# A change to a kernel

A Trainium2 kernel in raw Bass. Each change is traced through the code before it is run; then its result is given, and at the end why.

## The inputs

From the reference program:

~~~python
D_MODEL = 1024
BATCH = 1
SEQ = 256
DEPTH = 2
EXPAND = 2
D_INNER = EXPAND * D_MODEL
N_MEM = 256
EPS = 1e-6
NEG = -1e30
BIG = 1e30
POOL_WINDOWS = (2, 4, 8, 16)
POOL_WIDTH = 3 * D_INNER // 8
POOL_GROUP = POOL_WIDTH // len(POOL_WINDOWS)
RET_HEADS = 4
RET_DK = 128
RET_DV = 192
RET_CHUNK = 128
ROPE_BASE = 10000.0
MEM_HEADS = 4
MEM_DH = 128
MEM_WIDTH = MEM_HEADS * MEM_DH
NSA_HEADS = 12
NSA_KV = 2
NSA_HPG = NSA_HEADS // NSA_KV
NSA_DH = 128
CMP_BLOCK = 32
CMP_STRIDE = 16
CMP_HIDDEN = 256
SLC_BLOCK = 64
SLC_TOPK = 8
WINDOW = 512
NSA_QBLOCK = 32
REL_BUCKETS = 32
REL_MAX_DIST = 128
EVEN_SPLITS = (POOL_WIDTH, RET_HEADS * RET_DK, RET_HEADS * RET_DK, RET_HEADS * RET_DV, MEM_WIDTH, D_INNER)
ODD_SPLITS = (NSA_HEADS * NSA_DH,) + (NSA_KV * NSA_DH,) * 6 + (3 * NSA_HEADS, MEM_WIDTH, D_INNER)
EVEN_COLS = sum(EVEN_SPLITS)
ODD_COLS = sum(ODD_SPLITS)
GRID_W = 64
NA_HEADS = 8
NA_HEAD_DIM = 64
NA_WIN_ROWS = 8
NA_WIN_COLS = 16
MLA_HEADS = 8
MLA_Q_RANK = 384
def setup_inputs(seed=0):
    out = dict(first_inputs(seed))
    for name, value in second_inputs(seed + 1).items():
        if name != "x":
            out[name + "_2"] = value
    return out
def setup_inputs(seed=0):
    import zlib
    import numpy as np
    out = dict(_drawn_inputs(seed))
    spreads = {}
    factors = {'mem_norm_g': 8.0,
     'od_cmp_pe': 3.039,
     'od_cmp_b1': 8.0,
     'norm_mix_2': 7.392,
     'na_rpb_2': 6.171,
     'mla_q_norm_2': 8.0,
     'mla_kv_norm_2': 8.0,
     'norm_moe_2': 3.784,
     'norm_ple_2': 178.154,
     'norm_final_2': 181.211}
    for name, (base, spread) in spreads.items():
        noise = np.random.default_rng([zlib.crc32(name.encode()), seed]).standard_normal(out[name].shape)
        drawn = base * np.exp(spread * noise) if base else spread * noise
        out[name] = __import__('jax').numpy.asarray(drawn.astype(out[name].dtype))
    for name, factor in factors.items():
        out[name] = (out[name] * factor).astype(out[name].dtype)
    return out
~~~

## The kernel

This version passes the check below. Parts that the changes do not touch are left out, as marked.

~~~python
from contextlib import ExitStack
import numpy as np
import concourse.bass as bass
from concourse import mybir
ALU = mybir.AluOpType
ACT = mybir.ActivationFunctionType
F32 = mybir.dt.float32
AX = mybir.AxisListType.X
P = 128
T = 256
TT = T // P
D = 1024
KC = D // P
# ... lines 14 to 17 left out
RH, RDK, RDV = 4, 128, 192
HALFV = RDV // 2
MH = 4
NH, NKV, HPG = 12, 2, 6
CB, CS, NCMP = 32, 16, 15
# ... lines 23 to 28 stand in the diff
NADR, NADC = 15, 31
GRIDW = 64
MLH, MLN, MLR, MLV = 8, 64, 32, 64
QR, KVR = 384, 256
NE, CAP = 16, 32
NBIAS = 5 * NADC + GRIDW
GC_MEM, GC_EVEN, GC_ODD, GC_POOL, GC_B1, GC_L = 0, 8, 16, 24, 32, 36
GL = 29
GROWS = GC_L + LAYERS * GL
def const_arrays():
# ... lines 39 to 41 left out
    def put(name, a):
        a = np.asarray(a, np.float32).reshape(P, -1)
        at[name] = (sum(c.shape[1] for c in cols), a.shape[1])
        cols.append(a)
# ... lines 46 to 61 left out
    put("namask", np.where((kc >= start[:, None]) & (kc < start[:, None] + 16), 0.0, NEG))
# ... lines 63 to 68 stand in the diff
    dec = np.where(diff >= 0, np.exp(lg[:, None, None] * np.maximum(diff, 0)), 0.0) * RDK ** -0.5
    decay = dec.transpose(1, 0, 2).reshape(P, RH * T).astype(np.float32)
# ... lines 71 to 74 left out
    hot = np.zeros((BUCKETS + 1, 512), np.float32)
    hot[bucket, np.arange(512)] = 1.0
# ... lines 77 to 81 left out
        self.eng, self.sem, self.base, self.n, self.saved = eng, sem, 0, 0, []
    def link(self, ins):
        self.n += 1
        ins.then_inc(self.sem, 1)
        self.eng.wait_ge(self.sem, self.base + self.n)
# ... lines 87 to 108 left out
def attention(heads, fill, s="S", t="T", v="V"):
    fill = list(fill)
    take = lambda: [fill.pop(0)] if fill else []
# ... lines 112 to 115 left out
        out += [(t, h)] + take() + [(v, h)]
# ... lines 117 to 123 stand in the diff
        + [("RS", 0)] + proj("e_gate", 4) + [("RS", 1), ("RO", 0)] + proj("e_gate", 5)
        + [("RS", 2), ("RT", 0), ("RO", 1)] + proj("e_gate", 6) + proj("e_za", 1)
# ... lines 126 to 134 stand in the diff
          for e in [("NT", h)] + ([("NS", h + 1)] if h + 1 < NH else [])
# ... lines 136 to 140 left out
LAYER = (proj("naq", 0, 1) + proj("nak", 0, 1) + proj("nav", 0, 1)
# ... lines 142 to 152 stand in the diff
        k = FIRST_TASKS.index((name, i))
# ... lines 154 to 156 left out
    before = len(range(b, len(FIRST_TASKS), PBANKS))
# ... lines 158 to 165 left out
def units_of(entry):
    if entry[0] == "proj":
        name, i = entry[1:]
        n = SHARE.get(name, 1)
        return [(name, i // n)] if i % n == 0 else []
# ... lines 171 to 182 stand in the diff
    with ctx:
        def sem(name):
            return ctx.enter_context(nc.semaphore(name))
# ... lines 186 to 188 left out
        banks = [ctx.enter_context(nc.psum_tensor(f"bank{i}", [P, 512], F32)) for i in range(8)]
        scratch = nc.dram_tensor("bias_rows", [NH, 512], F32, kind="Internal").ap()
        bias_tiles = nc.dram_tensor("bias_tiles", [P, NH, BIASW], F32, kind="Internal").ap()
        rpb_rows = nc.dram_tensor("rpb_rows", [LAYERS, P, NAH, NBIAS], F32, kind="Internal").ap()
        top = [0]
        def take(words):
            top[0] += words
            assert top[0] <= WORDS, top[0]
            return top[0] - words
        def view(off, rows, *dims, start=0):
            n = int(np.prod(dims))
            v = big[start:start + rows, off:off + n]
            if len(dims) == 1:
                return v
            names = "abcd"[:len(dims)]
            return v.rearrange(f"p ({' '.join(names)}) -> p {' '.join(names)}",
                               **{c: d for c, d in zip(names, dims)})
# ... lines 206 to 210 left out
        uT = view(take(KC * T), P, KC, T)
        ncon = sum(n for _, n in at.values())
        con_at = take(ncon)
        def con(name):
            o, n = at[name]
            return big[:, con_at + o:con_at + o + n]
        ident = con("ident")
        gT_at = take(GROWS)
        gT = view(gT_at, P, GROWS)
        gl = view(take(GL), P, GL)
        peT_at = take(64)
# ... lines 222 to 228 left out
        G_at = take(20 * T)
        G = view(G_at, P, 20, T)
        memx = view(G_at, P, TT, D)
        memT_at = take(KC * T)
        memT = view(memT_at, P, KC, T)
        finalg = view(memT_at, P, D)
        lastg = view(G_at, P, D)
        arena = top[0]
# ... lines 237 to 240 left out
        e_xq, e_mk, e_mv = (view(xq_at + 1024 * i, P, *d) for i, d in enumerate([(4, T), (4, T), (TT, 512)]))
# ... lines 242 to 249 left out
        decay = view(take(RH * T), P, RH, T)
# ... lines 251 to 255 left out
        qT_at = take(NH * T)
        qT = view(qT_at, P, NH, T)
        o_xq, o_mk, o_mv = (view(qT_at + 1024 * i, P, *d) for i, d in enumerate([(4, T), (4, T), (TT, 512)]))
        ksw = view(take(2 * NKV * T), P, 2, NKV, T)
# ... lines 260 to 270 stand in the diff
        cz, ct = view(cz_at, P, 4, 32), view(cz_at + 128, P, 4, 32)
# ... lines 272 to 285 left out
        Q = view(F_at, P, TT, MLH, MLN + MLR)
# ... lines 287 to 293 left out
        ptile = view(take(512), P, TT, T)
# ... lines 295 to 305 left out
        pwb = view(B_at + 2048, P, TT, D)
# ... lines 307 to 315 stand in the diff
        rpb_out, biastile_out = sem("rpb_out"), sem("biastile_out")
        side_in = sem("side_in")
        units_in = [sem(f"unit_in{s}") for s in range(RING)]
        begun = sem("weights_begun")
        rows_clear, setup_psum, setup_sb = sem("rows_clear"), sem("setup_psum"), sem("setup_sb")
# ... lines 321 to 326 left out
        probs_ready, pT_psum, pT_ready, pv_done, pv_read = (
            sem(n) for n in ("probs_ready", "pT_psum", "pT_ready", "pv_done", "pv_read"))
        n_sc, n_read, n_max, n_exp, n_fac, n_probs, n_tp, n_pT, n_pv, n_y = (
            sem("nsa_" + n) for n in ("scores", "scores_read", "max", "exp", "factor", "probs", "pT_psum", "pT", "pv", "y"))
        qkT_psum, qkT_ready = sem("qkT_psum"), sem("qkT_ready")
# ... lines 332 to 339 stand in the diff
            sem(n) for n in ("layer_gains", "lnT_psum", "lnT_ready", "q_rope", "QT_psum", "QT_ready", "merged"))
        wout_done, x_ready = sem("wout_done"), sem("x_ready")
        rt_psum, rt_max, rt_exp, aff_ready, rtT, rank, rankT, idx_ready = (
            sem("route_" + n) for n in ("logits", "max", "exp", "aff", "affT", "rank", "rankT", "idx"))
# ... lines 344 to 347 left out
        ple_pT, ple_pTs, ple_th = sem("ple_pT_psum"), sem("ple_pT"), sem("ple_tanh")
# ... lines 349 to 363 left out
        def wait_evicted(eng, l, name, i):
            _, b, n = task_at(l, name, i)
            eng.wait_ge(evict[b], n)
# ... lines 367 to 376 left out
        def out_at(l, j):
            return j if l is None else 2 + l
# ... lines 379 to 396 left out
# ... lines 397 to 402 stand in the diff
                         o_xq=3108, o_gate=3620)
# ... lines 404 to 450 left out
            def tall_l(m, l, n, c0, cols, r0=0, rows=None):
                rows = rows or n
                load(rows_of(m, l, n, r0, rows, c0, cols).rearrange("(k p) c -> p k c", p=P), P, rows // P, cols)
            with sp.Fori(0, LAYERS) as l:
                w.enter(l, PER_LAYER)
                for unit in LAYER_UNITS:
# ... lines 457 to 463 left out
                    elif name == "wq":
# ... lines 465 to 470 stand in the diff
                        tall_l(a["w_out_2"], l, D, 0, D, OUT_ROWS[2][unit[2]][0], 256)
                with sp.Fori(0, NE) as e:
# ... lines 473 to 477 left out
                    for half in range(2):
                        for fb in range(2):
                            src = flat(a["moe_w2_2"])[bass.ds(le * D, D), half * 512:(half + 1) * 512]
# ... lines 481 to 490 stand in the diff
            sp.dma_start(lastg, bass.AP(g.tensor, 0, [[0, P], [1, D]])).then_inc(lastg_in, 16)
            sp.wait_ge(y_out, 2)
            sp.dma_start(out[0].rearrange("(t p) d -> p t d", p=P), x).then_inc(stored, 16)
            sp.wait_ge(stored, 16)
        @block.tensor
        def _(pe):
# ... lines 497 to 506 left out
                def mark(s, ins):
                    if s.first:
                        ins.then_inc(begun, 1)
                        s.first = False
                    return ins
            unit = [None]
            def tr(dst, src):
                rows = src.shape[0]
                return nc.tensor.transpose(dst, src, ident[0:rows, 0:rows])
            def norm_T(l, j):
                pe.wait_ge(u_ready, 2 * (normT_at(l, j) + 1))
                for b in range(4):
                    for k in range(2 * b, 2 * b + 2):
                        for t in range(TT):
                            ins = tr(banks[4 + b][:, (k % 2) * T + t * P:(k % 2) * T + (t + 1) * P],
                                     u[:, t, k * P:(k + 1) * P])
                    ins.then_inc(uT_psum, 1)
            def wait_uT(l, j):
                pe.wait_ge(uT_ready, 6 * (normT_at(l, j) + 1))
# ... lines 526 to 537 left out
            def project(l, name, i):
                k, b, n = task_at(l, name, i)
                if i % SHARE.get(name, 1) == 0:
                    unit[0] = Unit()
                if not isinstance(n, int) or n > 1:
                    pe.wait_ge(evict[b], n - 1)
                bank, U = banks[b], unit[0]
                if name in ("e_mk", "o_mk"):
                    ins = feat(bank, U.at(P, KC, 256), P, memT, KC)
                elif name in ("e_mv", "o_mv"):
# ... lines 548 to 581 left out
                elif name in ("ya", "yb"):
                    src = naT if name == "ya" else mlT
                    if name == "ya" and i == 0:
                        pe.wait_ge(pv_read, att_at(l, NAH - 1) + 1)
                    if name == "yb" and i == 0:
# ... lines 587 to 594 stand in the diff
# ... lines 595 to 597 left out
            def scores(l, h, i, kind):
                bank = banks[3 + h % 2]
# ... lines 600 to 608 stand in the diff
# ... lines 609 to 634 left out
            def values(l, h, i, kind):
# ... lines 636 to 641 stand in the diff
                        v = (e_mv if kind == "e" else o_mv)[:, kt, h * P:(h + 1) * P]
# ... lines 643 to 650 left out
            def out_proj(l, j):
# ... lines 652 to 661 left out
# ... lines 662 to 667 stand in the diff
                    U = Unit()
# ... lines 669 to 681 left out
# ... lines 682 to 702 stand in the diff
# ... lines 703 to 752 left out
                    elif what == "cmp":
# ... lines 754 to 756 left out
                        for kv in range(2):
                            pe.wait_ge(c_x, kv + 1)
# ... lines 759 to 771 stand in the diff
                        for hc in range(2):
# ... lines 773 to 829 left out
            with pe.Fori(0, LAYERS) as l:
# ... lines 831 to 833 left out
                for entry in LAYER:
# ... lines 835 to 863 left out
                    elif what == "QT":
# ... lines 865 to 869 left out
                        for hh in range(2):
                            for t in range(TT):
# ... lines 872 to 879 stand in the diff
                for t in range(TT):
                    for k in range(KC):
# ... lines 882 to 887 stand in the diff
# ... lines 888 to 890 left out
# ... lines 891 to 896 stand in the diff
# ... lines 897 to 935 left out
                    for half in range(2):
                        for t in range(TT):
# ... lines 938 to 963 stand in the diff
            rows("mem_norm_g", GC_MEM, KC, 0)
# ... lines 965 to 967 left out
            for l in range(LAYERS):
                r = GC_L + l * GL
                for c, (name, n) in zip((0, 8, 16, 24, 27), (("norm_mix_2", 8), ("norm_moe_2", 8), ("norm_ple_2", 8),
# ... lines 971 to 988 stand in the diff
                act.wait_ge(norm_rstd, norm_at(l, j) + 1)
                A(u[:, 0, :], src[:, 0, :], ACT.Copy, scale=rstd[:, 0:1]).then_inc(u_ready, 1)
            def norm_out(l, j, dst, gains):
                for b in (2, 3):
                    act.wait_ge(uT_psum, 4 * normT_at(l, j) + b + 1)
                    for k in (2 * b, 2 * b + 1):
                        A(dst[:, k, :], banks[4 + b][:, (k % 2) * T:(k % 2 + 1) * T], ACT.Copy,
                          scale=gains[:, k:k + 1]).then_inc(uT_ready, 1)
            def copy(dst, src, s):
                return A(dst, src, ACT.Copy).then_inc(s, 1)
            COPY = {
# ... lines 1000 to 1015 left out
            TANH = {"o_gl": lambda i, b: (gts, b[:, :, 0:3 * NH]),
                    "ga": lambda i, b: (G[:, 2 * i:2 * i + 2, :], b),
                    "gb": lambda i, b: (G[:, 8 + 2 * i:10 + 2 * i, :], b)}
            def evacuate(l, name, i):
                bank = bank_of(l, name, i)
                b = bank[:, :].rearrange("p (t c) -> p t c", t=2)
                if name in G_OF:
                    gi = GATES.index((name, i))
                    r = G_OF[name](i)[0]
                    wait_done(act, l, name, i)
                    if gi >= 2:
                        wait_evicted(act, l, *GATES[gi - 2])
                    A(th[0:r, gi % 2], b[0:r], ACT.Tanh, scale=0.5).then_inc(tanh_ready, 1)
                elif name in COPY:
                    wait_done(act, l, name, i)
                    if name == "e_za":
                        act.wait_ge(rows_clear, 3)
                        if i:
                            act.wait_ge(pooled_ready, i)
                    dst, src = COPY[name](i, b)
                    inc_evicted(A(dst, src, ACT.Copy), l, name, i)
                elif name in TANH:
                    wait_done(act, l, name, i)
                    dst, src = TANH[name](i, b)
                    inc_evicted(A(dst, src, ACT.Tanh, scale=0.5), l, name, i)
                elif name == "wq":
                    wait_done(act, l, name, i)
                    dst = Q[:, i % 2, 4 * (i // 2):4 * (i // 2) + 4, :]
                    inc_evicted(A(dst, bank[:, 0:384].rearrange("p (h c) -> p h c", h=4), ACT.Copy), l, name, i)
                elif name == "wkv":
                    wait_done(act, l, name, i)
                    if i % 3 < 2:
                        h0 = 4 * (i // 3) + 2 * (i % 3)
                        ins = A(KT[0:MLN, h0:h0 + 2, :], b[0:MLN], ACT.Copy)
                    else:
                        ins = A(mlv[:, :, 256 * (i // 3):256 * (i // 3) + 256], b, ACT.Copy)
                    inc_evicted(ins, l, name, i)
                elif name == "pg":
                    wait_done(act, l, name, i)
                    if i >= 2:
                        act.wait_ge(x_ple, TT + 4 * l + i - 1)
                    inc_evicted(A(th[:, i % 2], b, ACT.Tanh, scale=0.5), l, name, i)
# ... lines 1058 to 1065 left out
            def copy_pT(h, i, dst):
                act.wait_ge(pT_psum, i + 1)
# ... lines 1068 to 1103 stand in the diff
                          scale=0.5).then_inc(c_ready, 1)
# ... lines 1105 to 1124 left out
            with act.Fori(0, LAYERS) as l:
# ... lines 1126 to 1133 left out
                for entry in LAYER:
# ... lines 1135 to 1142 left out
                    elif what == "QT":
                        act.wait_ge(QT_psum, 4 * l + h + 1)
# ... lines 1145 to 1155 stand in the diff
                    copy(comb, banks[7][:, T:2 * T], comb_ready)
                    act.wait_ge(up_done, 2 * m + 1)
                    A(mth, banks[5][:, 0:256], ACT.Tanh, scale=0.5).then_inc(th_ready, 1)
                    act.wait_ge(hT_psum, m + 1)
# ... lines 1160 to 1170 stand in the diff
        @block.vector
        def _(dve):
            V = nc.vector
            steps = Steps(dve, v_step)
            def norm_stats(l, j, src):
                wait_norm_src(dve, l, j)
# ... lines 1177 to 1191 stand in the diff
                    V.scalar_tensor_tensor(out=x[:, t, :], in0=x[:, t, :], scalar=rstd[:, t:t + 1], in1=g,
# ... lines 1193 to 1202 left out
            def evacuate(l, name, i):
                evacuate_task(l, name, i)
                if name in G_OF or name in ("e_rq", "e_rk", "pool", "ya"):
                    wait_evicted(dve, l, name, i)
# ... lines 1207 to 1280 left out
            def add_out(l, j):
                for c in range(4):
                    dve.wait_ge(wout_done, 4 * out_at(l, j) + c + 1)
# ... lines 1284 to 1304 stand in the diff
                    elif what == "V":
# ... lines 1306 to 1344 left out
                    elif what == "cmp":
# ... lines 1346 to 1351 stand in the diff
                                    strided(sx_at + (kv * NKV + g) * T, P, (1, CB), (CS, NCMP)),
                                    strided(peT_at + kv * CB, P, (1, CB), (0, NCMP)), ALU.add)
# ... lines 1354 to 1359 stand in the diff
                        for n in range(4):
                            dve.wait_ge(c_z, 2 * n + 2)
# ... lines 1362 to 1401 left out
            with dve.Fori(0, LAYERS) as l:
# ... lines 1403 to 1405 left out
                for entry in LAYER:
# ... lines 1407 to 1451 left out
                    elif what == "LN":
# ... lines 1453 to 1457 left out
                        V.tensor_tensor(lnq[:, 0:2, :], half(banks[5][:, :]), gb_(24, 2), ALU.mult).then_inc(ln_ready, 1)
# ... lines 1459 to 1461 left out
# ... lines 1462 to 1467 stand in the diff
# ... lines 1468 to 1491 left out
                with dve.Fori(0, NE) as e:
# ... lines 1493 to 1508 left out
                    for half in range(2):
                        for t in range(TT):
                            dve.wait_ge(scattered, 4 * m + 2 * half + t + 1)
                            xs = x[:, t, half * 512:(half + 1) * 512]
# ... lines 1513 to 1523 stand in the diff
            norm_last(LAYERS, 0, lastg, y_out)
        @block.gpsimd
        def _(pool):
# ... lines 1527 to 1533 left out
            def norm(l, j):
                pool.wait_ge(norm_ss, 2 * (norm_at(l, j) + 1))
                if l is not None:
                    stand(pool)
                steps.link(g.tensor_scalar(ms, ss, 1.0 / D, EPS, ALU.mult, ALU.add))
                g.tensor_tensor(rstd, ms, neghalf[:, 0:2], ALU.pow).then_inc(norm_rstd, 1)
            def normalise(h, i, buf):
# ... lines 1541 to 1554 stand in the diff
# ... lines 1555 to 1624 left out
    consts, at, decay, hot = const_arrays()
# ... lines 1626 to 1633 left out
~~~

## The check

Each version is built for the chip and then run in the instruction-level simulator with its race detector on. The run must end, and the outputs must be finite and agree with the reference within bounds. A version can fail by a data race, a semaphore race, a deadlock, NaN or inf, wrong values, a read of memory that it has not written, or a refusal by the build. The simulator fills memory that was never written with NaN and refuses most reads of bytes that still belong to an earlier tile.

## Change 1, to the kernel above

~~~diff
--- before.py
+++ after.py
@@ -23,6 +23,7 @@
 BUCKETS = 32
 WIN = (2, 4, 8, 16)
 PAD = 16
+CPAD = 32
 BIASW = 384
 LAYERS = 2
 NAH, NAD = 8, 64
@@ -63,6 +64,7 @@
     put("cmask", (i >= CB - 1))
     put("neghalf", np.full((P, TT * RH), -0.5))
     put("ones", np.ones((P, T)))
+    put("quad", np.tile(np.eye(32), (4, 1)))
     consts = np.concatenate(cols, axis=1).astype(np.float32)
     lg = np.log(1.0 - np.exp2(-5.0 - np.arange(RH, dtype=np.float64)))
     diff = np.arange(T)[None, :] - i[:, None]
@@ -117,7 +119,8 @@
     return out + fill
 def proj(name, *idx):
     return [("proj", name, i) for i in idx]
-EVEN = (proj("e_xq", 0, 1) + proj("e_mk", 0, 1) + proj("e_mv", 0, 1)
+EVEN = ([("norm", 0), ("normT", 0), ("norm", 1), ("uT", 0)] + proj("e_mk", 0) + [("normT", 1)]
+        + proj("e_mk", 1) + proj("e_mv", 0) + [("bias", 0), ("uT", 1)] + proj("e_xq", 0, 1) + proj("e_mv", 1)
         + attention(MH, proj("e_gate", 8, 9) + proj("e_rq", 0, 1) + proj("e_rk", 0))
         + proj("e_rk", 1) + proj("e_rv", 0) + [("qkT", i) for i in range(4)] + proj("e_rv", 1, 2)
         + proj("e_za", 0)
@@ -126,9 +129,10 @@
         + [("RS", 3), ("RT", 1), ("RO", 2)] + proj("e_gate", 7, 0) + proj("e_za", 2)
         + [("RT", 2), ("RO", 3)] + proj("e_gate", 1) + proj("e_za", 3)
         + [("RT", 3)] + proj("e_gate", 2, 3) + proj("pool", 0, 1, 2, 3) + [("out", 0)])
-ODD = (proj("o_xq", 0, 1) + proj("o_mk", 0, 1) + proj("o_mv", 0, 1)
+ODD = ([("norm", 2)] + proj("o_mk", 0, 1) + [("normT", 2)] + proj("o_mv", 0) + [("uT", 2)] + proj("o_xq", 0, 1) + proj("o_mv", 1)
        + attention(MH, proj("o_gate", 6, 7) + proj("o_kc", 0) + proj("o_vc", 0) + proj("o_ks", 0))
-       + proj("o_kw", 0) + proj("o_vs", 0) + proj("o_vw", 0) + proj("o_gl", 0) + proj("o_q", 0) + [("cmp", 0)]
+       + proj("o_kw", 0) + [("cmp", 0)] + proj("o_vs", 0) + [("cmpT", 0)] + proj("o_vw", 0) + proj("o_gl", 0)
+       + proj("o_q", 0) + [("cmpO", 0)]
        + [("NS", 0)] + proj("o_q", 1)
        + [e for h, f in enumerate([("o_gate", 0), ("o_q", 2), ("o_gate", 1), ("o_q", 3), ("o_gate", 2), ("o_q", 4),
                                    ("o_gate", 3), ("o_q", 5), ("o_gate", 4), None, ("o_gate", 5), None])
@@ -142,11 +146,11 @@
          + [(e[0], e[1]) if e[0] != "proj" else e for e in _NA[:-1]] + [("latent", 0)] + proj("gb", 0) + _NA[-1:]
          + [("LN", 0)] + proj("wq", 0, 1, 2, 3) + proj("wkv", 0, 1, 2, 3, 4, 5) + [("QT", i) for i in range(4)]
          + [(e[0], e[1] + NAH) if e[0] != "proj" else e for e in _ML]
-         + proj("yb", 0, 1, 2, 3) + [("out", 2)])
-PLE_A = [("pT", 0)] + proj("pw", 0, 1, 2, 3)
-PLE_B = proj("pg", 0, 1, 2, 3)
+         + [("pT", 0)] + proj("yb", 0, 1, 2, 3) + [("out", 2)])
+PLE_W = proj("pw", 0, 1, 2, 3)
+PLE_G = proj("pg", 0, 1, 2, 3)
 FIRST_TASKS = [e[1:] for e in EVEN + ODD if e[0] == "proj"]
-LAYER_TASKS = [e[1:] for e in LAYER + PLE_A + PLE_B if e[0] == "proj"]
+LAYER_TASKS = [e[1:] for e in LAYER + PLE_W + PLE_G if e[0] == "proj"]
 PBANKS = 3
 def task_at(l, name, i):
     if l is None:
@@ -171,12 +175,14 @@
     if entry[0] == "out":
         return [("out", entry[1], i) for i in range(len(OUT_ROWS[entry[1]]))]
     if entry[0] == "cmp":
-        return [("cmp1", i) for i in range(8)] + [("cmp2", 0)]
+        return [("cmp1", i) for i in range(8)]
+    if entry[0] == "cmpO":
+        return [("cmp2", 0)]
     return []
 FIRST_UNITS = [u for e in EVEN + ODD for u in units_of(e)]
-LAYER_UNITS = [u for e in LAYER for u in units_of(e)]
+LAYER_UNITS = [u for e in LAYER + PLE_W for u in units_of(e)]
 MOE_UNITS = 12
-PLE_UNITS = [u for e in PLE_A + PLE_B for u in units_of(e)]
+PLE_UNITS = [u for e in PLE_G for u in units_of(e)]
 PER_LAYER = len(LAYER_UNITS) + NE * MOE_UNITS + len(PLE_UNITS)
 def build(nc, a, out, at):
     ctx = ExitStack()
@@ -260,11 +266,12 @@
         vsw_at = G_at + 16 * T
         vsw = view(vsw_at, P, 2, TT, NKV * P)
         biasT_at = take(NH * BIASW)
-        sx_at = take(2944)
+        sx_at = take(3072)
         S_W = 528
         kvc = view(sx_at, P, 2, NKV, T)
         X_at = sx_at + 2 * NKV * T
-        Xc = view(X_at, P, 2, CB, NKV * NCMP)
+        Xc = view(X_at, P, 2, CB, CPAD)
+        hs = view(qT_at + 10 * T, P, 2, T)
         o_P, o_pT = view(X_at, P, 2, TT, T), view(u_at, P, 2, TT, T)
         npT = [u_at + 1024 * i for i in range(2)]
         cz_at = take(4 * 64)
@@ -307,9 +314,9 @@
         pT = view(B_at + 1536, P, TT, T)
         grow = view(arena, P, P)
         perow = view(arena + 128, 64, P)
-        table = view(arena + 256, BUCKETS + 1, NH)
-        hot = view(arena + 512, BUCKETS + 1, 512)
-        brow = view(arena + 1024, NH, 512)
+        table = view(G_at + 8 * T, BUCKETS + 1, NH)
+        hot = view(G_at + 8 * T + 16, BUCKETS + 1, 512)
+        brow = view(G_at + 10 * T + 16, NH, 512)
         consts_in, mem_in, x_in, rows_in, table_in = (sem(n) for n in ("consts_in", "mem_in", "x_in", "rows_in", "table_in"))
         decay_in, biasrow_out, biasT_in, finalg_in, lastg_in = (
             sem(n) for n in ("decay_in", "biasrow_out", "biasT_in", "finalg_in", "lastg_in"))
@@ -332,8 +339,8 @@
         r_sc, r_att, r_o, r_var, r_rstd, r_on, r_tp, r_y = (
             sem("ret_" + n) for n in ("scores", "att", "o", "var", "rstd", "on", "oT_psum", "y"))
         pooled_ready = sem("pooled")
-        gates_ready, c_x, c_h, c_z, c_s, c_out, c_ready = (
-            sem(n) for n in ("nsa_gates", "cmp_x", "cmp_hidden", "cmp_z", "cmp_silu", "cmp_psum", "cmp_ready"))
+        gates_ready, c_x, c_h, c_hs, c_hT, c_z, c_s, c_out, c_ready = (
+            sem(n) for n in ("nsa_gates", "cmp_x", "cmp_hidden", "cmp_hidden_sb", "cmp_hiddenT", "cmp_z", "cmp_silu", "cmp_psum", "cmp_ready"))
         nabias, lat_ss, lat_rstd, lat_ready, krr_ready = (
             sem(n) for n in ("na_bias", "latent_ss", "latent_rstd", "latent_ready", "krope_ready"))
         gl_ready, ln_psum, ln_ready, qrope, QT_psum, QT_ready, merged = (
@@ -397,6 +404,7 @@
         def _(sp):
             sp.dma_start(memx, a["mem"][0].rearrange("(t p) d -> p t d", p=P)).then_inc(mem_in, 16)
             sp.dma_start(x, a["x"][0].rearrange("(t p) d -> p t d", p=P)).then_inc(x_in, 16)
+            sp.wait_ge(rows_in, 16 * 15)
             w = Ring()
             e_off = dict(e_za=0, e_rq=768, e_rk=1280, e_rv=1792, e_xq=2560, e_gate=3072)
             o_off = dict(o_q=0, o_kc=1536, o_vc=1792, o_ks=2048, o_vs=2304, o_kw=2560, o_vw=2816, o_gl=3072,
@@ -465,6 +473,8 @@
                         tall_l(a["mla_wq_up_2"], l, QR, 384 * i, 384)
                     elif name == "wkv":
                         tall_l(a["mla_wkv_up_2"], l, KVR, 512 * i, 512)
+                    elif name == "pw":
+                        tall_l(a["ple_w_2"], l, 256, 512 * i, 512)
                     elif name in ("ya", "yb"):
                         tall_l(a["w_na_o_2"] if name == "ya" else a["w_mla_o_2"], l, 512, 512 * i, 512)
                     else:
@@ -481,10 +491,7 @@
                             load(src.rearrange("(j b p) c -> b p j c", b=2, p=P)[fb], P, 4, 512)
                     w.leave(NE)
                 for name, i in PLE_UNITS:
-                    if name == "pw":
-                        tall_l(a["ple_w_2"], l, 256, 512 * i, 512)
-                    else:
-                        tall_l(a["ple_gate_w_2"], l, D, 256 * i, 256)
+                    tall_l(a["ple_gate_w_2"], l, D, 256 * i, 256)
                 w.leave(LAYERS)
             sp.wait_ge(x_ready, 4 * (2 + LAYERS))
             g = a["norm_final_2"]
@@ -587,8 +594,7 @@
                         pe.wait_ge(pv_read, att_at(l, NAH + MLH - 1) + 1)
                     ins = feat(bank, U.at(P, 4, 512)[:, :, (i % 2) * 256:(i % 2 + 1) * 256], P, src, 4)
                 elif name == "pw":
-                    if i == 0:
-                        pe.wait_ge(ple_pTs, l + 1)
+                    pe.wait_ge(x_ready, 4 * out_at(l, 2) + b + 1)
                     ins = tok(bank, U.at(P, 2, 512), 256, pT, 2, (i % 2) * 256)
                 elif name == "pg":
                     ins = tok(bank, U.at(P, KC, 256), 256, uT, KC)
@@ -600,9 +606,9 @@
                 if not isinstance(i, int) or i >= 2:
                     pe.wait_ge(exp_done, 2 * (i - 1))
                 if kind == "e" and h == 0:
-                    wait_evicted(pe, None, "e_mk", 0), wait_evicted(pe, None, "e_mk", 1), wait_evicted(pe, None, "e_mv", 1)
-                if kind == "o" and h == 0:
-                    wait_evicted(pe, None, "o_mk", 0), wait_evicted(pe, None, "o_mk", 1), wait_evicted(pe, None, "o_mv", 1)
+                    pe.wait_ge(setup_sb, 3)
+                if kind in "eo" and h % 2 == 0:
+                    wait_evicted(pe, None, kind + "_mk", h // 2), wait_evicted(pe, None, kind + "_xq", h // 2)
                 if kind == "na" and h == 0:
                     for nm in ("nak", "nav"):
                         for c in range(2):
@@ -636,6 +642,8 @@
                 pe.wait_ge(pT_ready, i + 1)
                 if not isinstance(i, int) or i >= 1:
                     pe.wait_ge(pv_read, i)
+                if kind in "eo" and h % 2 == 0:
+                    wait_evicted(pe, None, kind + "_mv", h // 2)
                 n, p0 = P, 0
                 for kt in range(TT):
                     if kind in "eo":
@@ -662,6 +670,7 @@
                 if j == 2:
                     pe.wait_ge(exp_done, 2 * att_at(l, NAH + MLH))
                     pe.wait_ge(merged, 4 * (l + 1))
+                    pe.wait_ge(ple_pTs, l + 1)
                 src = G
                 n = len(OUT_ROWS[j])
                 for i, (_, rows) in enumerate(OUT_ROWS[j]):
@@ -682,21 +691,21 @@
             pe.wait_ge(rows_in, 16 * 15)
             tr(banks[3][:, 0:P], grow)
             tr(banks[3][:, P:P + 64], perow).then_inc(setup_psum, 1)
-            pe.wait_ge(table_in, 32)
-            mm(banks[7][0:NH, :], table, hot, start=True, stop=True).then_inc(setup_psum, 1)
-            pe.wait_ge(setup_sb, 3)
-            norm_T(None, 0)
-            norm_T(None, 1)
             for j, plan in enumerate((EVEN, ODD)):
                 kind = "eo"[j]
                 P_, _ = (e_P, e_pT) if j == 0 else (o_P, o_pT)
-                if j == 1:
-                    norm_T(None, 2)
-                wait_uT(None, 1 + j)
                 for entry in plan:
                     what, h = entry[0], entry[1]
                     if what == "proj":
                         project(None, *entry[1:])
+                    elif what == "normT":
+                        norm_T(None, h)
+                    elif what == "uT":
+                        wait_uT(None, h)
+                    elif what == "bias":
+                        pe.wait_ge(table_in, 32)
+                        pe.wait_ge(setup_sb, 2)
+                        mm(banks[3][0:NH, :], table, hot, start=True, stop=True).then_inc(setup_psum, 1)
                     elif what == "S":
                         scores(None, h, h + MH * j, kind)
                     elif what == "T":
@@ -759,13 +768,20 @@
                             for part in range(4):
                                 U = Unit()
                                 wv = U.at(P, KC, 256)
-                                for hc in range(2):
-                                    for k in range(KC):
-                                        ins = U.mark(mm(banks[3 + 2 * kv + hc][:, 0:30], wv[:, k, hc * P:(hc + 1) * P],
-                                                        Xc[:, kv, part * KC + k, :], start=part == 0 and k == 0,
-                                                        stop=part == 3 and k == KC - 1))
-                                    if part == 3:
-                                        ins.then_inc(c_h, 1)
+                                for k in range(KC):
+                                    cg = k % 4
+                                    ins = U.mark(mm(banks[3 + kv][32 * cg:32 * cg + 32, 0:256],
+                                                    Xc[:, kv, part * KC + k, :], wv[:, k, :],
+                                                    start=part == 0 and k < 4, stop=part == 3 and k >= 4))
+                            ins.then_inc(c_h, 1)
+                    elif what == "cmpT":
+                        for kv in range(2):
+                            pe.wait_ge(c_hs, kv + 1)
+                            for hc in range(2):
+                                ins = mm(banks[5][:, (2 * kv + hc) * CPAD:(2 * kv + hc + 1) * CPAD],
+                                         hs[:, kv, hc * P:(hc + 1) * P], con("quad"), start=True, stop=True)
+                        ins.then_inc(c_hT, 1)
+                    elif what == "cmpO":
                         U = Unit()
                         wv = U.at(P, 4, P)
                         pe.wait_ge(c_s, 4)
@@ -872,8 +888,15 @@
                                 ins = tr(banks[5 + h % 2][0:MLN + MLR, hh * T + t * P:hh * T + (t + 1) * P],
                                          Q[:, t, 2 * h + hh, :])
                         ins.then_inc(QT_psum, 1)
+                    elif what == "pT":
+                        for k in range(2):
+                            for t in range(TT):
+                                ins = tr(banks[3][:, k * T + t * P:k * T + (t + 1) * P], ptile[:, t, k * P:(k + 1) * P])
+                        ins.then_inc(ple_pT, 1)
                     elif what == "out":
                         out_proj(l, 2)
+                for entry in PLE_W[:2]:
+                    project(l, *entry[1:])
                 norm_T(l, 1)
                 wait_uT(l, 1)
                 pe.wait_ge(side_in, 48 * (l + 1))
@@ -882,6 +905,8 @@
                         ins = mm(banks[4][:, t * NE:(t + 1) * NE], uT[:, k, t * P:(t + 1) * P], rw[:, k, :],
                                  start=k == 0, stop=k == KC - 1)
                 ins.then_inc(rt_psum, 1)
+                for entry in PLE_W[2:]:
+                    project(l, *entry[1:])
                 pe.wait_ge(aff_ready, l + 1)
                 for t in range(TT):
                     ins = tr(banks[5][0:NE, t * P:(t + 1) * P], aff[:, t, :])
@@ -891,6 +916,8 @@
                 for t in range(TT):
                     ins = tr(banks[5][:, T + t * NE:T + (t + 1) * NE], tk[4][:, t * P:(t + 1) * P])
                 ins.then_inc(rankT, 1)
+                for _, name, i in PLE_W[-3:]:
+                    wait_evicted(pe, l, name, i)
                 pe.wait_ge(idx_ready, l + 1)
                 stand(pe)
                 with pe.Fori(0, NE) as e:
@@ -938,26 +965,16 @@
                             mm(banks[2 * t + half][:, :], comb[:, t * P:(t + 1) * P], ob[:, half * 512:(half + 1) * 512],
                                start=True, stop=True).then_inc(scattered, 1)
                     w.leave(NE)
-                for k in range(2):
-                    for t in range(TT):
-                        ins = tr(banks[4][:, k * T + t * P:k * T + (t + 1) * P], ptile[:, t, k * P:(k + 1) * P])
-                ins.then_inc(ple_pT, 1)
-                pe.wait_ge(x_acc, 4 * NE * (l + 1))
-                for entry in PLE_A[1:]:
-                    project(l, *entry[1:])
                 norm_T(l, 2)
                 wait_uT(l, 2)
-                for entry in PLE_B:
+                for entry in PLE_G:
                     project(l, *entry[1:])
                 w.leave(LAYERS)
         @block.scalar
         def _(act):
             A = nc.scalar.activation
             act.dma_start(big[:, con_at:con_at + ncon], a["consts"]).then_inc(consts_in, 16)
-            act.dma_start(decay.rearrange("p h t -> p (h t)"), a["decay"]).then_inc(decay_in, 16)
             act.wait_ge(rows_clear, 2)
-            act.dma_start(table[0:BUCKETS], a["rel_bias"]).then_inc(table_in, 16)
-            act.dma_start(hot, a["hot"]).then_inc(table_in, 16)
             def rows(name, r0, n, off, w=P):
                 src = bass.AP(a[name].tensor, off, [[w, n], [1, w]])
                 act.dma_start(grow[r0:r0 + n, 0:w], src).then_inc(rows_in, 16)
@@ -971,18 +988,9 @@
                                                              ("mla_q_norm_2", 3), ("mla_kv_norm_2", 2))):
                     rows(name, r + c, n, l * n * P)
             act.dma_start(perow, a["od_cmp_pe"][0].rearrange("v l d -> (v l) d")).then_inc(rows_in, 16)
-            rpb = a["na_rpb_2"]
-            for l in range(LAYERS):
-                for half in range(2):
-                    src = bass.AP(rpb.tensor, l * (NAH * NADR * NADC) + (5 - half) * NADC + 15,
-                                  [[NADR * NADC, NAH], [-1, GRIDW], [1, NBIAS]])
-                    act.dma_start(rpb_rows[l, half * GRIDW:(half + 1) * GRIDW].rearrange("c h n -> h c n"),
-                                  src).then_inc(rpb_out, 16)
-            act.wait_ge(setup_sb, 3)
-            act.dma_start(scratch, brow).then_inc(biasrow_out, 16)
-            act.wait_ge(biasrow_out, 16)
-            src = bass.AP(scratch.tensor, P - 1, [[512, NH], [-1, P], [1, BIASW]])
-            act.dma_start(bias_tiles.rearrange("p h n -> h p n"), src).then_inc(biastile_out, 16)
+            act.dma_start(table[0:BUCKETS], a["rel_bias"]).then_inc(table_in, 16)
+            act.dma_start(hot, a["hot"]).then_inc(table_in, 16)
+            act.dma_start(decay.rearrange("p h t -> p (h t)"), a["decay"]).then_inc(decay_in, 16)
             def norm_in(l, j, src):
                 wait_norm_src(act, l, j)
                 A(u[:, 0, :], src[:, 0, :], ACT.Square, accum_out=ss[:, 0:1]).then_inc(norm_ss, 1)
@@ -1068,36 +1076,56 @@
                 if not isinstance(i, int) or i >= 2:
                     act.wait_ge(pv_done, i - 1)
                 copy(dst[:, h % 2].rearrange("p t c -> p (t c)"), banks[5 + h % 2][:, :], pT_ready)
-            norm_in(None, 0, memx)
-            norm_out(None, 0, memT, gT[:, GC_MEM:])
-            norm_in(None, 1, x)
-            norm_out(None, 1, uT, gT[:, GC_EVEN:])
+            NORM = {0: (memx, memT, gT[:, GC_MEM:]), 1: (x, uT, gT[:, GC_EVEN:]), 2: (x, uT, gT[:, GC_ODD:])}
             for j, plan in enumerate((EVEN, ODD)):
                 P_, pT_ = (e_P, e_pT) if j == 0 else (o_P, o_pT)
-                if j == 1:
-                    norm_in(None, 2, x)
-                    act.wait_ge(biastile_out, 16)
-                    act.dma_start(view(biasT_at, P, NH, BIASW), bias_tiles).then_inc(biasT_in, 16)
-                    norm_out(None, 2, uT, gT[:, GC_ODD:])
                 for entry in plan:
                     what, h = entry[0], entry[1]
                     if what == "proj":
                         evacuate(None, *entry[1:])
+                    elif what == "norm":
+                        norm_in(None, h, NORM[h][0])
+                        if h == 2:
+                            act.wait_ge(biastile_out, 16)
+                            act.dma_start(view(biasT_at, P, NH, BIASW), bias_tiles).then_inc(biasT_in, 16)
+                    elif what == "normT":
+                        if h == 0:
+                            act.wait_ge(setup_sb, 2)
+                        norm_out(None, h, *NORM[h][1:])
+                    elif what == "bias":
+                        act.wait_ge(setup_sb, 3)
+                        act.dma_start(scratch, brow).then_inc(biasrow_out, 16)
+                        rpb = a["na_rpb_2"]
+                        for l in range(LAYERS):
+                            for half in range(2):
+                                src = bass.AP(rpb.tensor, l * (NAH * NADR * NADC) + (5 - half) * NADC + 15,
+                                              [[NADR * NADC, NAH], [-1, GRIDW], [1, NBIAS]])
+                                act.dma_start(rpb_rows[l, half * GRIDW:(half + 1) * GRIDW]
+                                              .rearrange("c h n -> h c n"), src).then_inc(rpb_out, 16)
                     elif what == "S":
                         exps(h, h + MH * j, P_, P ** -0.5, True)
                     elif what == "T":
                         copy_pT(h, h + MH * j, pT_)
                     elif what == "qkT":
+                        if h == 0:
+                            act.wait_ge(biasrow_out, 16)
+                            src = bass.AP(scratch.tensor, P - 1, [[512, NH], [-1, P], [1, BIASW]])
+                            act.dma_start(bias_tiles.rearrange("p h n -> h p n"), src).then_inc(biastile_out, 16)
                         act.wait_ge(qkT_psum, h + 1)
                         dst = (rqT if h < 2 else rkT)[:, 2 * (h % 2):2 * (h % 2) + 2, :]
                         copy(dst, banks[5 + h % 2][:, :].rearrange("p (h c) -> p h c", h=2), qkT_ready)
                     elif what == "cmp":
+                        for kv in range(2):
+                            act.wait_ge(c_h, kv + 1)
+                            copy(hs[:, kv, :], banks[3 + kv][:, 0:256], c_hs)
+                    elif what == "cmpT":
+                        act.wait_ge(c_hT, 1)
                         for n in range(4):
-                            act.wait_ge(c_h, n + 1)
-                            A(cz[:, n, 0:30], banks[3 + n][:, 0:30], ACT.Identity,
+                            A(cz[:, n, 0:30], banks[5][:, n * CPAD:n * CPAD + 30], ACT.Identity,
                               bias=gT[:, GC_B1 + n:GC_B1 + n + 1]).then_inc(c_z, 1)
                             act.wait_ge(c_z, 2 * n + 1)
                             A(ct[:, n, 0:30], cz[:, n, 0:30], ACT.Tanh, scale=0.5).then_inc(c_z, 1)
+                    elif what == "cmpO":
                         act.wait_ge(c_out, 1)
                         A(kcmp[:, 0:30], banks[7][:, 0:30], ACT.Copy, scale=0.5).then_inc(c_ready, 1)
                         A(vcmp, banks[7][0:NCMP, P:3 * P].rearrange("p (g c) -> p g c", g=2), ACT.Copy,
@@ -1145,11 +1173,15 @@
                         copy(QT[:, 2 * h:2 * h + 2, :],
                              banks[5 + h % 2][0:MLN + MLR, :].rearrange("p (h c) -> p h c", h=2), QT_ready)
                 norm_in(l, 1, x)
+                for entry in PLE_W[:2]:
+                    evacuate(l, *entry[1:])
                 norm_out(l, 1, uT, gl[:, 8:])
                 act.wait_ge(rt_max, l + 1)
                 for t in range(TT):
                     A(aff[:, t, :], banks[4][:, t * NE:(t + 1) * NE], ACT.Exp, bias=rt[:, t:t + 1],
                       accum_out=rt[:, 2 + t:3 + t]).then_inc(rt_exp, 1)
+                for entry in PLE_W[2:]:
+                    evacuate(l, *entry[1:])
                 with act.Fori(0, NE) as e:
                     m = l * NE + e
                     act.wait_ge(gathered, 2 * m + 2)
@@ -1160,11 +1192,9 @@
                     copy(hT, banks[7][:, 0:256], hT_ready)
                     act.wait_ge(down_done, 2 * m + 1)
                     copy(ob[:, 0:512], banks[5][:, :], ob_ready)
-                for entry in PLE_A[1:]:
-                    evacuate(l, *entry[1:])
                 norm_in(l, 2, x)
                 norm_out(l, 2, uT, gl[:, 16:])
-                for entry in PLE_B:
+                for entry in PLE_G:
                     evacuate(l, *entry[1:])
             wait_norm_src(act, LAYERS, 0)
             A(u[:, 0, :], x[:, 0, :], ACT.Square, accum_out=ss[:, 0:1]).then_inc(norm_ss, 1)
@@ -1177,15 +1207,19 @@
                 V.tensor_tensor_reduce(out=u[:, 1, :], in0=src[:, 1, :], in1=src[:, 1, :], scale=1.0, scalar=0.0,
                                        op0=ALU.mult, op1=ALU.add, accum_out=ss[:, 1:2]).then_inc(norm_ss, 1)
                 dve.wait_ge(norm_rstd, norm_at(l, j) + 1)
-            def norm(l, j, src, dst, gains):
+            def norm_rows(l, j, src):
                 norm_stats(l, j, src)
                 V.tensor_scalar(u[:, 1, :], src[:, 1, :], rstd[:, 1:2], None, ALU.mult).then_inc(u_ready, 1)
+            def norm_cols(l, j, dst, gains):
                 for b in (0, 1):
                     dve.wait_ge(uT_psum, 4 * normT_at(l, j) + b + 1)
                     V.tensor_tensor(dst[:, 2 * b:2 * b + 2, :], banks[4 + b][:, :].rearrange("p (k c) -> p k c", k=2),
                                     gains[:, 2 * b:2 * b + 2].unsqueeze(2).broadcast_to([P, 2, T]),
                                     ALU.mult).then_inc(uT_ready, 1)
                 dve.wait_ge(uT_ready, 6 * (normT_at(l, j) + 1))
+            def norm(l, j, src, dst, gains):
+                norm_rows(l, j, src)
+                norm_cols(l, j, dst, gains)
             def norm_last(l, j, g, signal):
                 norm_stats(l, j, x)
                 for t in range(TT):
@@ -1284,21 +1318,25 @@
                     xs = x[:, c // 2, (c % 2) * 512:(c % 2 + 1) * 512]
                     done(dve, V.scalar_tensor_tensor(out=xs, in0=banks[c][:, :], scalar=0.5, in1=xs, op0=ALU.mult,
                                                      op1=ALU.add), x_ready, 4 * out_at(l, j) + c + 1)
-            dve.wait_ge(setup_psum, 1)
-            V.tensor_copy(gT, banks[3][:, 0:GROWS]).then_inc(setup_sb, 1)
-            V.tensor_copy(view(peT_at, P, 64), banks[3][:, P:P + 64]).then_inc(setup_sb, 1)
-            dve.wait_ge(setup_psum, 2)
-            V.tensor_copy(brow, banks[7][0:NH, :]).then_inc(setup_sb, 1)
-            dve.wait_ge(setup_sb, 3)
-            norm(None, 0, memx, memT, gT[:, GC_MEM:])
-            norm(None, 1, x, uT, gT[:, GC_EVEN:])
+            NORM = {0: (memx, memT, gT[:, GC_MEM:]), 1: (x, uT, gT[:, GC_EVEN:]), 2: (x, uT, gT[:, GC_ODD:])}
             for j, plan in enumerate((EVEN, ODD)):
-                if j == 1:
-                    norm(None, 2, x, uT, gT[:, GC_ODD:])
                 for entry in plan:
                     what, h = entry[0], entry[1]
                     if what == "proj":
                         evacuate(None, *entry[1:])
+                    elif what == "norm":
+                        norm_rows(None, h, NORM[h][0])
+                        if h == 0:
+                            dve.wait_ge(setup_psum, 1)
+                            V.tensor_copy(gT, banks[3][:, 0:GROWS]).then_inc(setup_sb, 1)
+                            V.tensor_copy(view(peT_at, P, 64), banks[3][:, P:P + 64]).then_inc(setup_sb, 1)
+                            dve.wait_ge(setup_sb, 2)
+                    elif what == "normT":
+                        norm_cols(None, h, *NORM[h][1:])
+                    elif what == "bias":
+                        dve.wait_ge(setup_psum, 2)
+                        V.tensor_copy(brow, banks[3][0:NH, :]).then_inc(setup_sb, 1)
+                        dve.wait_ge(setup_sb, 3)
                     elif what == "S":
                         smax(h, h + MH * j, P ** -0.5)
                         recip(h, h + MH * j)
@@ -1346,6 +1384,7 @@
                         dve.wait_ge(pT_psum, 2 * MH)
                         for kv in range(2):
                             wait_evicted(dve, None, ("o_kc", "o_vc")[kv], 0)
+                            steps.link(V.memset(Xc[:, kv, :, NKV * NCMP:], 0.0))
                             for g in range(NKV):
                                 ins = V.tensor_tensor(
                                     Xc[:, kv, :, g * NCMP:(g + 1) * NCMP],
@@ -1354,6 +1393,7 @@
                                 if g == 0:
                                     steps.link(ins)
                             done(dve, ins, c_x, kv + 1)
+                    elif what == "cmpO":
                         wait_evicted(dve, None, "o_gl", 0)
                         steps.link(V.tensor_scalar(gts, gts, 0.5, 0.5, ALU.mult, ALU.add))
                         steps.link(V.tensor_scalar(gts[:, 0, 0:NH], gts[:, 0, 0:NH], con("cmask"), None, ALU.mult))
@@ -1462,6 +1502,10 @@
                         V.tensor_copy(KT[MLN:MLN + MLR], banks[6][0:MLR, T:2 * T].unsqueeze(1)
                                       .broadcast_to([MLR, MLH, T])).then_inc(ln_ready, 1)
                         dve.wait_ge(ln_ready, 4 * (l + 1))
+                    elif what == "pT":
+                        dve.wait_ge(ple_pT, l + 1)
+                        V.tensor_copy(pT, banks[3][:, :].rearrange("p (k c) -> p k c", k=2)).then_inc(ple_pTs, 1)
+                        dve.wait_ge(ple_pTs, l + 1)
                     elif what == "out":
                         add_out(l, 2)
                 norm(l, 1, x, uT, gl[:, 8:])
@@ -1513,11 +1557,8 @@
                             V.tensor_tensor(xs, banks[2 * t + half][:, :], xs, ALU.add).then_inc(x_acc, 1)
                             dve.wait_ge(x_acc, 4 * m + 2 * half + t + 1)
                     steps.leave(NE)
-                dve.wait_ge(ple_pT, l + 1)
-                V.tensor_copy(pT, banks[4][:, :].rearrange("p (k c) -> p k c", k=2)).then_inc(ple_pTs, 1)
-                dve.wait_ge(ple_pTs, l + 1)
                 norm(l, 2, x, uT, gl[:, 16:])
-                for entry in PLE_B:
+                for entry in PLE_G:
                     evacuate(l, *entry[1:])
                 steps.leave(LAYERS)
             dve.wait_ge(lastg_in, 16)
@@ -1541,14 +1582,12 @@
                 pool.wait_ge(recip_done, i + 1)
                 g.tensor_tensor(buf[:, h % 2], buf[:, h % 2], rsum[:, h % 2, :].unsqueeze(2).broadcast_to([P, TT, T]),
                                 ALU.mult).then_inc(probs_ready, 1)
-            norm(None, 0)
-            norm(None, 1)
             for j, plan in enumerate((EVEN, ODD)):
-                if j == 1:
-                    norm(None, 2)
                 for entry in plan:
                     what, h = entry[0], entry[1]
-                    if what == "T":
+                    if what == "norm":
+                        norm(None, h)
+                    elif what == "T":
                         normalise(h, h + MH * j, e_P if j == 0 else o_P)
                     elif what == "RO":
                         pool.wait_ge(r_var, h + 1)
~~~

### Trace

1. The hunks in order.
- Constants: `CPAD = 32` and a `quad` constant of [128, 32].
- Plans EVEN and ODD: norm, normT, uT and bias become entries. `o_mk`/`o_mv` now sit ahead of `normT` 2, and cmp splits into cmp, cmpT, cmpO.
- LAYER gains `pT`; PLE_A and PLE_B become PLE_W and PLE_G; the unit lists follow.
- SBUF: `sx_at` grows to 3072, `Xc` is padded, `hs` is added, and `table`, `hot`, `brow` move into G.
- Semaphores `c_hs`, `c_hT` are added. SP waits for `rows_in`, and `pw` loads with the layer units.
- PE: `pw` waits `x_ready`; score and value waits change; `out` 2 waits `ple_pTs`; the bias matmul goes to bank 3; cmp uses column tiles in banks 3 and 4, cmpT uses bank 5; `pT` uses bank 3; evicted waits are added before the experts.
- ACT, DVE and Pool follow the plan entries. Setup DMAs on ACT are reordered, and `norm` splits into rows and columns.

2. Padding space. `kvc` takes 2*2*256 = 1024 words and `Xc` takes 2*32*32 = 2048, giving 3072, which equals the new take. Growth is 128 words.
Does any column of `Xc` stay unwritten? The memset writes 30:32, and g=0 and g=1 write 0:15 and 15:30. DVE links the memset and first add, and `done(..., c_x, kv + 1)` comes after the last add. All 32 columns are written before PE reads them.

3. Column-tiled compression. The stationary operand is [128, 32], the moving one [128, 256], and the output is partitions 32*cg to 32*cg+31.
- Part 0, k=0..3 start quadrants 0..3 of the bank.
- k=4 returns to quadrant 0 with no start. In part 3, k=4..7 stop quadrants 0..3.
The Trainium skill, PSUM page, says a first matmul clears its bank times the quadrants it writes. Starting quadrant 1 therefore leaves quadrant 0's bits alone. Each quadrant sums eight products, and the four together cover all 32.

4. cmpT. `hs[:, kv, hc*P:...]` is K=128, M=128, against `quad` [128, 32]. Row 32*cg+c adds into column c, so the four partials are summed. Outputs go to bank 5 columns 0:32, 32:64, 64:96 and 96:128. Each is a single matmul, so clearing the bank's bits harms no open sum. ACT reads `n * CPAD` with n = 2*kv+hc, the same order as `GC_B1 + n`.
ACT's bank 5 copies for earlier attention precede `c_hs` on its strict FIFO, and PE waits for `c_hs`.

5. Does `hs` destroy live data? It lies at 10T..12T of `qT`, over the second half of `o_mv` (8T..12T). Its last reader is the value matmul of odd head 3, issued before cmp. Matmuls complete in program order and ACT waits for `c_h`, so that read has finished. `o_q` 5 overwrites the place far later, after cmpT on PE.

6. Setup buffers. `memx` covers G_at..G_at+2048 and `table` begins at 2048. `hot` is 2064..2576 and `brow` is 2576..3088. The scratch DMA still reads `brow` after `bias`. ACT waits `biasrow_out` at `qkT` 0, ahead of `e_gate` 4. The G rows of `e_gate` 8 and 9 come from `G_OF`, which is left out. Bank 3 is reused for bias after `setup_sb` 2, and the first score waits for 3.

7. Norms 0 and 1. ACT's `norm_out` for 0 waits `uT_psum` 4 before `norm_in` 1 writes `u[:, 0, :]`. DVE waits `uT_psum` 2, then all six `uT_ready`, which include ACT's four that follow `uT_psum` 3 and 4. The second use of `u` is ordered.

8. Start of ODD. EVEN ends with `("out", 0)`, whose results are taken by
`done(dve, V.scalar_tensor_tensor(out=xs, in0=banks[c][:, :], ...), x_ready, 4 * out_at(l, j) + c + 1)`
for c = 0..3. So DVE reads banks 0, 1, 2, 3 after `wout_done` 1, 2, 3, 4.
Before, PE then ran `norm_T(None, 2)`, which opens with `pe.wait_ge(u_ready, 2 * (...))`. `u_ready` for norm 2 follows the norm of x, which DVE itself computes after its four adds. That removed wait kept PE off banks 0..2 until they were read.

9. What does PE now meet after output 0? ODD gives PE nothing for `("norm", 2)`. Next is `proj("o_mk", 0, 1)`, and `normT` comes only after both.
`project` waits `evict[b]` to n-1, which counts earlier projection tasks in that bank. The last of those were the pool projections, evicted before output 0 could consume them. The add increments `x_ready`, not `evict[b]`. The branch is `ins = feat(bank, U.at(P, KC, 256), P, memT, KC)`. `Unit()` concerns weights, and memT has been ready since EVEN.
Bank b is one of 0..2 because `PBANKS = 3`, and each holds an output chunk. `o_mk` 0 and 1 thus write two of those banks, and `o_mv` 0 after `normT` 2 is safe.

10. Could another printed wait close it? `x_ready` is waited by PE only in the new `pw` branch: `pe.wait_ge(x_ready, 4 * out_at(l, 2) + b + 1)`. That line covers the same hazard after output 2, but `o_mk` has no counterpart. The internals of `feat`, `Unit` and the end of `out_proj` are left out; the earlier plan needed no such wait there. On the printed lines the DVE read of bank b and the PE write of bank b are unordered. The PSUM page names simultaneous use of one bank and quadrant by two engines as a collision.

11. Layer changes. `pw` 0..3 wait for the relevant output chunk. The last three are evicted before expert 0 writes banks 0..3, and the fourth shares a bank with one of them. `pT` transposes read `ptile` before the printed `side_in` wait of 48*(l+1), which earlier preceded them. Lines that might order this load are left out, so this is a second possible race. The placement of `pwb` and `pT` against expert buffers also cannot be settled from the printed lines.

12. Weighing. The compression algebra and the moved setup close. The strongest finding is step 9: a removed `u_ready` wait leaves `o_mk` free to overwrite output banks while DVE adds them. It comes before the layer loop and would be reported as an unordered PSUM access. The `ptile` read is the weaker candidate and of the same kind. A hidden wait in the output routine is what could save it. The forecast is a data race.

Verdict before the run: it fails with a data race (chance of passing: 17 in 100).

### Result

The version failed with a data race.

~~~text
PsumBankConflict: PSUM bank conflict (core 0): DVE READ(bank1) and the earlier PE WRITE(bank1) both use PSUM bank 1, partitions 0-31, and nothing orders them: the earlier instruction is PE instruction #655 and engine DVE is only synchronized with PE instructions through #645.
Prior Instruction I-1398 :  PE Matmult out=[dt.float32@bank1_set:[[512, 128], [1, 256]]] in=[dt.float32@big_set+15236:[[28500, 128], [1, 256]], dt.float32@ring_set+5888:[[24576, 128], [1, 128]]] start_tensor_calc=False stop_tensor_calc=True tile_size=(128, 128) tile_position=(0, 0) 
Current Instruction I-4842 : DVE TensorScalarPtr wait:S[wout_done]>=2 out=[dt.float32@big_set+512:[[28500, 128], [1, 512]]] in=[dt.float32@bank1_set:[[512, 128], [1, 512]], 0.5, dt.float32@big_set+512:[[28500, 128], [1, 512]]] op0=AluOpType.mult reverse0=False op1=AluOpType.add reverse1=False apply_transpose=False is_tensor_scalar_addr=False is_scalar_tensor_tensor=True is_tensor_tensor_scan=False negate_second_output=False  update:S[x_ready]++1
~~~

## Trying a fix

Step 9 found it: PE #655 is `o_mk` 0 in bank 1, while DVE, at `wout_done` >= 2, still reads chunk 1 of output 0. PE must wait for `x_ready` b + 1. Step 11's `ptile` read likewise lost its `side_in` wait, which likely covers that load.

~~~diff
--- before.py
+++ after.py
@@ -551,4 +551,6 @@
                 bank, U = banks[b], unit[0]
                 if name in ("e_mk", "o_mk"):
+                    if name == "o_mk":
+                        pe.wait_ge(x_ready, 4 * out_at(None, 0) + b + 1)
                     ins = feat(bank, U.at(P, KC, 256), P, memT, KC)
                 elif name in ("e_mv", "o_mv"):
@@ -890,4 +892,5 @@
                         ins.then_inc(QT_psum, 1)
                     elif what == "pT":
+                        pe.wait_ge(side_in, 48 * (l + 1))
                         for k in range(2):
                             for t in range(TT):
~~~

`x_ready` reaches b + 1 only after DVE has added chunk b, and DVE needs nothing from `o_mk` for that, so the wait orders bank b without a cycle. The `side_in` wait could deadlock only if those loads are issued behind a later step. The larger risk is a fault in ODD or the layer loop that the first one hid, such as `pT` at `B_at + 1536` overlapping live attention data, which the printed lines do not settle. Chance of passing: 66 in 100.

The patched version passed the check.

The run confirms that the `x_ready` wait orders `o_mk` after the adds; the patched version was not run on a chip. That wait cures the fault and gives up only the unsafe overlap. The `side_in` hunk guesses at left-out lines, so it may be more order than needed. It holds the `pT` transposes until the side loads land. The deadlock that the forecast feared did not occur.

## Why change 1 failed

The rule is that accesses by two engines to one PSUM bank in the same 32-partition quadrant need an order. The Trainium skill's PSUM page says that such an overlap raises an error and spoils reads, so a chip is exposed too, and an early overwrite corrupts x. Before the change the `u_ready` wait in `norm_T(None, 2)` gave that order, since DVE's share of the count follows all four adds.

The trace in hindsight. The forecast of the trace was right. Steps 8 and 9 decided it: the lost `u_ready` wait, and `o_mk` held only by `evict[b]`. Step 1 is false in saying "`o_mk`/`o_mv` now sit ahead of `normT` 2". Only `o_mk` 0 and 1 do; `o_mv` 0 and 1 follow it, as step 9 later has it for `o_mv` 0. Step 10 rested on printed lines alone, with `feat`, `Unit` and the end of `out_proj` unseen; the message confirms that nothing there orders the pair. Step 9 stopped at "two of those banks"; EVEN holds 31 projections, so with three rotating banks `o_mk` 0 and 1 likely fall in banks 1 and 2. Step 11's second suspicion, the `ptile` read before `side_in`, was only a guess at left-out lines; the patched version adds the wait.

To carry over. When work that writes PSUM is moved ahead of a wait, check who else last used its banks: an eviction count that covers projections does not cover an output add in the same banks.
